# Transformer layer: spatial gating, retention, then PEER product-key experts

A Trainium2 kernel in raw Bass, and a series of changes to it. Each change is traced through the code, then its result is given.

The kernel runs 512 tokens as four tiles through a projection and mixing stage, a first layer norm, a product-key expert layer and a second layer norm. `static_jobs` builds one list that TensorE and ScalarE walk to its end and the Vector engine walks up to `FRONT`; each matrix job fills a PSUM bank, and `full[b]` and `free[b]` hand that bank to its consumer and back. The first two tiles fetch 256 expert rows through six-slot rings `urow` and `vrow`: GpSimd issues the indirect DMAs, `product_row` takes the dots, and `add_row` adds the weighted rows 32 trips later. The other two tiles are computed densely over all expert blocks, streamed through `dring` and gated in `X`, with sums kept in `acc`. Named semaphores such as `s_h`, `s_gel`, `s_vadd` and `s_zn` order the remaining hand-offs between engines.

## The inputs

The reference program's inputs, by name, type and shape:

~~~text
x: float32 [1, 512, 1024]
w_in: float32 [1, 1024, 3072]
sgu_ln_w: float32 [1, 512]
sgu_ln_b: float32 [1, 512]
sgu_w_s: float32 [1, 4, 128, 128]
sgu_b: float32 [1, 4, 128]
ret_decay_fwd: float32 [1, 4]
ret_decay_bwd: float32 [1, 4]
ret_gn_w: float32 [1, 512]
w_out: float32 [1, 1024, 1024]
ln1_w: float32 [1, 1024]
ln1_b: float32 [1, 1024]
peer_w_q: float32 [1, 1024, 2048]
peer_sub_keys: float32 [1, 8, 2, 128, 128]
peer_u: float32 [1, 16384, 1024]
peer_v: float32 [1, 16384, 1024]
ln2_w: float32 [1, 1024]
ln2_b: float32 [1, 1024]
~~~

## The kernel

This version passes the check below. Parts that the changes do not touch are left out, as marked.

~~~python
import numpy as np
import concourse.bass as bass
from concourse import mybir
from contextlib import ExitStack
P = 128
SEQ, D = 512, 1024
NT = SEQ // P
KC = D // P
GW = 512
HEADS = 4
PH, TOPK, NK = 8, 16, 128
RING = 6
TILE0 = 4
ZSTAT_ROW = 272
GATHERED = 2
GUNITS = GATHERED * PH
DENSE = (NT - GATHERED) * P
HALF = NK // 2
DPAIRS = 4
FILL = list(range(16, HALF)) + list(range(16))
ROWS = GUNITS * TOPK
GROUPS = DENSE // 8
LAG = 2 * TOPK
EARLY = 4
EARLY_STEP = 16 * EARLY // GROUPS
LATE = HALF // 2 - EARLY
ROUND_ROW = 84
FIRST_ROWS = 9
CHOICES_ROW = 24
LATER_CHOICES = {ROUND_ROW + 1: 7, ROUND_ROW + 6: 8, ROUND_ROW + 12: 9, ROUND_ROW + 18: 10, ROUND_ROW + 24: 11, ROUND_ROW + 90: 12}
QUARTER = HALF // 2
TEAMS = DENSE // 16
SPREAD = ((1, 0), (1, 1))
def team_rows(r, s):
    first = {(0, 1): ROUND_ROW + 1, (1, 0): ROUND_ROW + 31, (1, 1): ROUND_ROW + 61}[r, s]
    return [first + m * 15 // 8 for m in range(TEAMS)]
def teams_after(n):
    return [(r, s, m) for r, s in SPREAD for m, row in enumerate(team_rows(r, s)) if row == n]
def products_after(n):
    return [k for k in range(HALF // 2) if n == team_rows(1, 1)[0] + (k + 2) * 15 // 8]
def sequence(r, n):
    if n < HALF:
        return n if r == 0 else HALF + n - 2 * LATE if n >= 2 * LATE else 2 * HALF + 2 * EARLY + n
    return 2 * HALF * r + n + (2 * EARLY if r == 0 else 0)
SEQUENCE = sorted((sequence(r, n), r, n) for r in range(2) for n in range(0, 2 * HALF, 2))
def chosen_before(n):
    units = [LATER_CHOICES[n]] if n in LATER_CHOICES else []
    if n % TOPK == 2 and n // TOPK + 2 < GUNITS and n // TOPK + 2 not in LATER_CHOICES.values():
        units.append(n // TOPK + 2)
    if n >= CHOICES_ROW and (n - CHOICES_ROW) % 2 == 0 and (n - CHOICES_ROW) // 2 < DENSE // P * PH:
        units.append(GUNITS + (n - CHOICES_ROW) // 2)
    return units
BATCH = 4
WIDE = 4
PAIRS = WIDE * TOPK + (TOPK - WIDE) * WIDE
HEAD_ORDER = list(range(TILE0, PH)) + list(range(TILE0))
ALPHA = 2.0 ** 0.25
EPS = 1e-5
SCALE = float(P) ** -0.5
STRIP = 2 * SEQ - P
NEG = -3.0e38
PIECES = 2
GATE_SCALE = 2.0 ** 14
GV, GU, GQ, GK, GRV, GG = range(6)
GROUP_COL = {GV: 512, GU: 0, GQ: 1024, GK: 1536, GRV: 2048, GG: 2560}
WRING = 4
WPART = 4
def static_jobs():
    jobs = []
    def add(kind, *arg, by):
        jobs.append((kind, arg, by))
    def split(g, *parts):
        for c in parts:
            jobs.append(("split", (g, c), None))
    def transposed(t):
        add("xT", t, 0, by="dve")
        add("xT", t, 1, by="dve")
# ... lines 78 to 109 left out
    def score(h):
        for m in range(NT):
            add("score", h, m, by="dve")
# ... lines 113 to 124 left out
    add("read", 3, by="dve")
    jobs.append(("norm", (3,), None))
    add("outA", 0, 0, by="dve")
    add("outA", 0, 1, by="dve")
    for h in range(HEADS):
        add("rT", h, by="act")
    front = len(jobs)
    for kind, *arg in (("out", 0, 0), ("out", 0, 1), ("outA", 1, 0), ("hT", 0, 0), ("hT", 0, 1),
                       ("query0", 0), ("keys0", 0), ("query0", 1), ("keys0", 1), ("outA", 1, 1),
                       ("out", 1, 0), ("out", 1, 1), ("out", 2, 0), ("out", 2, 1), ("query0", 2), ("keys0", 2),
                       ("out", 3, 0), ("dnorm", 2), ("out", 3, 1), ("query0", 3), ("keys0", 3),
                       ("hT", 1, 0), ("hT", 1, 1), ("hT", 2, 0), ("hT", 2, 1), ("dnorm", 3), ("hT", 3, 0),
                       ("hT", 3, 1)):
        if kind == "dnorm":
            jobs.append((kind, tuple(arg), None))
            continue
        add(kind, *arg, by="dve" if kind == "outA" or kind == "out" and arg[0] < GATHERED else "act")
    for t in range(GATHERED):
        jobs.append(("scale", (t,), None))
    for n in range(PH):
        if n == 4:
            jobs.append(("gelu", (0,), None))
        add("query", n, 0, by="act")
        if n:
            add("keys", n - 1, 0, by="act")
        add("query", n, 1, by="act")
        if n:
            add("keys", n - 1, 1, by="act")
    add("keys", PH - 1, 0, by="act")
    add("keys", PH - 1, 1, by="act")
    during = {(0, 2): 1, (0, 12): 2, (0, 26): 3, (1, 4): 8, (1, 11): 9, (1, 20): 10}
    def dense_first_half(r):
        for n in range(LATE if r == 1 else HALF // 2):
            if r == 1 and n < TEAMS:
                add("team", 1, 1, n, by="act")
                if n + 1 < TEAMS:
                    jobs.append(("onehot", (1, n + 1), None))
            add("act", r, n, by="act" if r == 0 else "dve")
            if (r, n) in during:
                jobs.append(("gelu", (during[r, n],), None))
            if (r, n) == (0, 21):
                jobs.append(("gates", (), None))
            if (r, n) == (0, 26):
                add("selT", 0, by="act")
                add("selT", 1, by="act")
    def gate_round():
        waiting = []
        for n in range(GROUPS):
            jobs.append(("half", (n,), None))
            while waiting and waiting[0] <= EARLY_STEP * (n - 1):
                add("act", 1, LATE + waiting.pop(0) // 16 - 1, by="dve")
            add("gate", n, by="dve")
            jobs.append(("early", (n,), None))
            if EARLY_STEP * (n + 1) // 16 > EARLY_STEP * n // 16:
                waiting.append(EARLY_STEP * (n + 1) // 16 * 16)
        for done in waiting:
            add("act", 1, LATE + done // 16 - 1, by="dve")
# ... lines 182 to 231 left out
def layer(nc, x, w_in, sgu_ln_w, sgu_ln_b, sgu_w_s, sgu_b, decay_fwd, decay_bwd, gn_w, w_out, ln1_w, ln1_b,
# ... lines 233 to 238 left out
    ALU, ACT = mybir.AluOpType, mybir.ActivationFunctionType
    AX = mybir.AxisListType
    JOBS, USED, FRONT = static_jobs()
    BANK = {(kind,) + arg: (b, n) for kind, arg, _, b, n in JOBS}
    TEAM = [("team",) + rs + (m,) for rs in SPREAD for m in range(TEAMS)]
    TEAM0 = {rs: k * TEAMS for k, rs in enumerate(SPREAD)}
    ctx = ExitStack()
    with ctx:
        def sb(name, shape, dt=f32):
            return ctx.enter_context(nc.sbuf_tensor(name, shape, dt))
        def sem(name):
            return ctx.enter_context(nc.semaphore(name))
        def parts(name, shape):
            with nc.sbuf_tensor(name, shape, f32r) as view:
                return view
# ... lines 254 to 263 left out
        def w_lo(g):
            return wparts[:, 2 * (g % 2), :, :]
        def w_hi(g):
            return wparts[:, 2 * (g % 2) + 1, :, :]
        def w_full(g):
            return wring[:, 2 * (g % 2), :, :]
# ... lines 270 to 274 left out
        S = pool_mem[:, 0:8192]
# ... lines 276 to 279 left out
        X = pool_mem[:, 4096:20480].rearrange("p (i n) -> p i n", i=HALF)
# ... lines 281 to 301 left out
        xT1 = xT[:, :, :].rearrange("p k n -> p (k n)")
        hT = xT1.rearrange("p (a k n) -> p a k n", a=2, k=KC)
        dring = [y[:, 2048:4096], big[:, 6 * D:8 * D], big[:, 14 * D:16 * D], xT1[:, 0:2048]]
        ohj = wr[:, :].bitcast(f16).rearrange("p (b q n t) -> p b q n t", b=2, q=2, t=4)
        lookd = wr[:, :].bitcast(bf16)
        ohi = sb("ohi", [P, 2, 2, PIECES, HALF, 4], f16)
        grid = sb("grid", [P, NK, 4], f16)
        table = sb("table", [P, TOPK, TOPK], bf16)
        work = sb("work", [P, 512])
        lookg = work[:, 0:256].bitcast(bf16)
        ohi16 = ohi[:].rearrange("p b q c n t -> p b (q c n t)").rearrange(
            "p b (q c n t) -> p b q c n t", q=4, c=PIECES, t=4)
        alpha_ident = ohi[:].rearrange("p b q c n t -> p (b q c n t)")[:, 0:2 * P].bitcast(f32)
        eq16 = work[:, 0:256].bitcast(f16).rearrange("p (q n t) -> p q n t", q=4, t=4)
        eqi = [work[:, 256 * k:256 * k + 256].bitcast(f16).rearrange("p (q n t) -> p q n t", q=2, t=4)
               for k in range(2)]
        ident = sb("ident", [P, P])
        zstat = sb("zstat", [P, 5, 2])
        zsum, zmean, zvar, zscale, zshift = (zstat[:, k, :] for k in range(5))
        zsq = [pool_mem[:, 4096 + a * D:4096 + (a + 1) * D] for a in range(2)]
        iota = sb("iota", [P, NK])
        dec = sb("dec", [P, 10, 2 * HEADS])
        ln_cols = dec[:, 0:2, :]
        dense_sum, dense_sq = (dec[:, 2 + k, 0:4].rearrange("p (a c) -> p a c", a=2) for k in range(2))
        dense_part, dense_mean, dense_var, dense_r, dense_shift = (dec[:, 4 + k, 0:2] for k in range(5))
        st = sb("st", [P, 8, 6])
# ... lines 328 to 347 left out
        dsum = sb("dsum", [P, 2 * PH])
        selT = sb("selT", [P, 2, DENSE], f16)
        pieces = sb("pieces", [P, DENSE // 4, PIECES, 4], f16)
        gateT = [work[:, 256:512], work[:, 0:256]]
        early_acts = [xh[:, GATHERED * D + 512 * k:GATHERED * D + 512 * k + 512] for k in range(EARLY)]
        ps = ctx.enter_context(nc.psum_tensor("ps", [P, 8, 512], f32))
        acc = [ps[:, 2 * k:2 * k + 2, :].rearrange("p a n -> p (a n)") for k in range(2)]
        full = [sem(f"bank_full{b}") for b in range(8)]
        free = [sem(f"bank_free{b}") for b in range(8)]
        s_x = [sem(f"x_loaded{t}") for t in range(NT)]
        s_w = [[sem(f"weights_loaded{s}_{c}") for c in range(WPART)] for s in range(2)]
        s_whi, s_gvlo, s_wlo = sem("weights_hi_ready"), sem("weights_gv_lo_ready"), sem("weights_lo_ready")
        s_wo = [sem(f"w_out_loaded{s}") for s in range(2)]
# ... lines 361 to 377 left out
        s_hz = sem("dense_h_normalised")
        s_h, s_hT, s_y = sem("h_ready"), sem("hT_ready"), sem("y_started")
        s_wq = [sem(f"wq_loaded{s}") for s in range(2)]
        s_wqd = sem("wq_used")
        s_qh, s_sc = sem("query_ready"), sem("key_scores_ready")
        s_qh0, s_sc0 = sem("query0_ready"), sem("key_scores0_ready")
        s_best, s_exp = sem("best_ready"), sem("exp_ready")
        s_idx = sem("indices_ready")
        s_u = [sem(f"urow_gathered{s}") for s in range(RING)]
        s_v = [sem(f"vrow_gathered{s}") for s in range(RING)]
        s_dot, s_gel, s_vadd = sem("dots_done"), sem("gelu_ready"), sem("vrows_added")
        s_blk = [sem(f"blocks_loaded{s}") for s in range(DPAIRS)]
        s_vblkd = sem("v_block_used")
        s_chosen, s_off, s_dexp = sem("dense_chosen"), sem("offsets_ready"), sem("dense_exp_ready")
        s_gates, s_selT = sem("gates_ready"), sem("selT_ready")
        s_oh, s_ohl = sem("onehots_ready"), sem("last_eight_onehots_ready")
        s_ohq = sem("last_four_onehots_ready")
        s_act, s_wgtd = sem("dense_gelu_ready"), sem("dense_weights_ready")
# ... lines 396 to 406 left out
        def w_low(engine, g, c):
            ks = slice(c * KC // WPART, (c + 1) * KC // WPART)
            return engine.tensor_tensor(w_lo(g)[:, ks, :], w_full(g)[:, ks, :], w_hi(g)[:, ks, :].bitcast(f32),
                                        ALU.subtract)
        block = ctx.enter_context(nc.Block())
        @block.sync
        def _(sp):
            def load_group(g, parts=range(WPART)):
                if g >= 2:
                    sp.wait_ge(s_wdone, g - 1)
                c0, n = GROUP_COL[g], KC // WPART
                for c in parts:
                    sp.dma_start(w_full(g)[:, c * n:(c + 1) * n, :], w_in3[:, c * n:(c + 1) * n, c0:c0 + GW]
                                 ).then_inc(s_w[g % 2][c], 16)
            def load_x(t):
                sp.dma_start(xh[:, t * D:(t + 1) * D], x[0, t * P:(t + 1) * P, :]).then_inc(s_x[t], 16)
            load_x(0)
            load_group(GV, (0,))
# ... lines 425 to 448 left out
            sp.wait_ge(s_strip, HEADS)
            sp.dma_start(ln_cols, ln1_cols).then_inc(s_lncol, 16)
            sp.wait_ge(s_scored, 1)
            for n, h in enumerate(list(range(TILE0)) + HEAD_ORDER):
# ... lines 453 to 482 left out
            for t in range(GATHERED, NT):
                for half in range(2):
                    sp.wait_ge(s_zout, 2 * (t - GATHERED) + half + 1)
                    c = half * 512
                    sp.dma_start(out3[:, t, c:c + 512], xh[:, t * D + c:t * D + c + 512]).then_inc(s_out, 16)
            sp.wait_ge(s_out, 32 * NT)
        @block.gpsimd
        def _(pool):
            nc.gpsimd.memset(ident[:], 0.0).then_inc(s_const, 1)
            nc.gpsimd.iota(iota[:], pattern=[[1, NK]], base=0, channel_multiplier=0,
                           allow_small_or_imprecise_dtypes=True).then_inc(s_const, 1)
            pool.wait_ge(s_const, 2)
            nc.gpsimd.affine_select(out=ident[:], in_=ident[:], compare_op=ALU.not_equal, fill=1.0, base=0,
                                    pattern=[[-1, P]], channel_multiplier=1).then_inc(s_const, 1)
            for g in range(GU, GG + 1):
                for c in range(WPART):
                    pool.wait_ge(s_whi, WPART * g + c + 1)
                    w_low(nc.gpsimd, g, c).then_inc(s_wlo, 1)
                if g == GK:
                    pool.wait_ge(s_mix, HEADS)
                    nc.gpsimd.iota(ahead, pattern=[[1, STRIP]], base=-(SEQ - P), channel_multiplier=-1,
                                   allow_small_or_imprecise_dtypes=True).then_inc(s_const, 1)
            pool.wait_ge(s_gain, 64)
            for t in range(NT):
                pool.wait_ge(s_gate, t + 1)
                nc.gpsimd.tensor_tensor(gate[:, t, :], gate[:, t, :], gains[:, 2, :], ALU.mult).then_inc(s_gg, 1)
            pool.wait_ge(s_gg, NT)
            for h in range(HEADS):
                pool.wait_ge(s_norm, h + 1)
                o = rnorm[:, h, :].rearrange("p (c n) -> p c n", c=NT)
                nc.gpsimd.tensor_tensor(o, o, gate[:, :, h * P:(h + 1) * P], ALU.mult).then_inc(s_rn, 1)
            pool.wait_ge(s_rT, HEADS)
            def gather_u(n):
                u, e = divmod(n, TOPK)
                if e == 0:
                    pool.wait_ge(s_idx, u + 1)
                if n >= RING:
                    pool.wait_ge(s_dot, n - RING + 1)
                nc.gpsimd.indirect_dma_start(urow[n % RING], None, peer_u2,
                                             bass.IndirectOffsetOnAxis(ap=idx[:, u, e:e + 1], axis=0)
                                             ).then_inc(s_u[n % RING], 16)
            def gather_v(n):
                u, e = divmod(n, TOPK)
                if n == 0:
                    pool.wait_ge(s_wdone, 8)
                if n >= RING:
                    pool.wait_ge(s_vadd, n - RING + 1)
                nc.gpsimd.indirect_dma_start(vrow[n % RING], None, peer_v2,
                                             bass.IndirectOffsetOnAxis(ap=idx[:, u, e:e + 1], axis=0)
                                             ).then_inc(s_v[n % RING], 16)
            for n in range(ROWS + LAG):
                if n < ROWS:
                    gather_u(n)
                if n >= LAG:
                    gather_v(n - LAG)
        @block.scalar
        def _(act):
            A = nc.scalar
            def copy(dst, src):
                return A.activation(dst, src, ACT.Copy)
            def exps(u):
                act.wait_ge(s_best, u + 1)
                A.activation(best[:, u, :], best[:, u, :], ACT.Exp, bias=negmax[:, u:u + 1],
                             accum_out=esum[:, u:u + 1]).then_inc(s_exp, 1)
            act.wait_ge(s_const, 3)
            A.activation(alpha_ident, ident[:], ACT.Copy, scale=ALPHA).then_inc(s_alpha, 1)
            A.activation(dots[:, 0, 0:1], ident[:, 0:1], ACT.Gelu)
            for kind, arg, by, b, n in JOBS:
                if kind == "scale":
                    t = arg[0]
                    act.wait_ge(s_h, 2 * t + 2)
                    A.activation(acc_rows[t], xh[:, t * D:(t + 1) * D], ACT.Copy, scale=ALPHA).then_inc(s_y, 1)
                    continue
                if kind in ("early", "expert"):
                    continue
                if kind == "dnorm":
                    a = arg[0] - GATHERED
                    act.wait_ge(s_hstat, a + 1)
                    for half in range(2):
                        z = xh[:, arg[0] * D + half * 512:arg[0] * D + half * 512 + 512]
                        A.activation(z, z, ACT.Identity, scale=dense_r[:, a:a + 1], bias=dense_shift[:, a:a + 1])
                        A.drain().then_inc(s_hz, 1)
                    continue
                if kind == "half":
                    n_ = arg[0]
                    if n_ >= 2:
                        b, n = BANK["gate", n_ - 2]
                        act.wait_ge(full[b], n + 1)
                    four = ohj[:, n_ % 2, 1]
                    for t in range(4):
                        c = 8 * n_ + 4 + t
                        A.activation(four[:, :, t], iota[:], ACT.Abs, bias=minus_key[:, c:c + 1])
                    A.drain()
                    A.activation(four, four, ACT.Relu, bias=1.0, scale=-1.0).then_inc(s_ohq, 1)
                    continue
                if kind == "onehot":
# ... lines 579 to 616 left out
                elif kind == "gu":
                    A.activation(mixT[:, arg[0], :], bank, ACT.Gelu).then_inc(free[b], 1)
                    A.drain().then_inc(s_gu, 1)
                    if arg[0] == 3:
                        act.wait_ge(s_adec, 1)
                        A.activation(dec[:, 3, :], dec[:, 2, :], ACT.Exp, scale=-1.0).then_inc(s_edec, 1)
                elif kind == "qkT":
                    w, t = arg
# ... lines 625 to 633 left out
                elif kind == "rg":
                    A.activation(gate[:, arg[0], :], bank, ACT.Silu).then_inc(free[b], 1)
                    A.drain().then_inc(s_gate, 1)
                elif kind == "rT":
                    copy(mixT[:, 4 + arg[0], :], bank).then_inc(free[b], 1)
                    A.drain().then_inc(s_rT, 1)
                elif kind == "out":
                    t, half = arg
                    a = t - GATHERED
                    A.activation(xh[:, t * D + half * 512:t * D + half * 512 + 512], bank, ACT.Copy,
                                 accum_out=dense_sum[:, a, half:half + 1])
                    if half == 1:
                        A.drain()
                        A.activation(dense_part[:, a:a + 1], dense_sum[:, a, 0:1], ACT.Copy, scale=-1.0 / D)
                        A.drain()
                        A.activation(dense_mean[:, a:a + 1], dense_sum[:, a, 1:2], ACT.Identity, scale=-1.0 / D,
                                     bias=dense_part[:, a:a + 1])
                        A.drain()
                        for c in range(2):
                            b_, _ = BANK["out", t, c]
                            A.activation(ps[:, b_, :], ps[:, b_, :], ACT.Square, bias=dense_mean[:, a:a + 1],
                                         accum_out=dense_sq[:, a, c:c + 1]).then_inc(free[b_], 1)
                        A.drain().then_inc(s_hvar, 1)
                elif kind == "hT" and arg[0] >= GATHERED:
                    t, half = arg
                    if t == GATHERED and half == 0:
                        act.wait_ge(s_lncol, 16)
                    for i in range(4):
                        k = 4 * half + i
                        last = A.activation(hT[:, 1, k, (t - GATHERED) * P:(t - GATHERED + 1) * P], bank4[:, i, :],
                                            ACT.Identity, scale=ln_cols[:, 0, k:k + 1], bias=ln_cols[:, 1, k:k + 1])
                    last.then_inc(free[b], 1)
                    A.drain().then_inc(s_hT, 1)
                elif kind == "hT":
                    t, half = arg
                    copy(hT[:, t // 2, 4 * half:4 * half + 4, (t % 2) * P:(t % 2 + 1) * P], bank4).then_inc(free[b], 1)
                    A.drain().then_inc(s_hT, 1)
                elif kind == "query0":
                    h = arg[0]
                    copy(qh0[:, h % 2, :, :], bank4[:, 0:2, :]).then_inc(free[b], 1)
                    A.drain().then_inc(s_qh0, 1)
                elif kind == "keys0":
                    h = arg[0]
                    copy(S4[:, 0, 2 * h:2 * h + 2, :], bank4[:, 0:2, :]).then_inc(free[b], 1)
# ... lines 678 to 683 left out
                elif kind == "keys":
                    n_, p = arg
                    h = HEAD_ORDER[n_]
                    t0 = 0 if h >= TILE0 else 1
                    copy(S4[:, t0:, 2 * h + p, :], bank4[:, t0:, :]).then_inc(free[b], 1)
                    A.drain().then_inc(s_sc, 1)
                elif kind == "act" and arg[0] == 0:
                    n_ = arg[1]
                    i = FILL[2 * n_]
                    if i == 0:
                        act.wait_ge(s_chosen, 2 * PH)
                    if i == 48:
                        act.wait_ge(s_h, 2 * GATHERED)
                    A.activation(X[:, i:i + 2, :], bank.rearrange("p (i n) -> p i n", i=2), ACT.Gelu
                                 ).then_inc(free[b], 1)
                    if n_ == HALF // 2 - 1:
                        A.drain().then_inc(s_act, 1)
                elif kind == "act" and arg[1] >= LATE:
                    A.activation(early_acts[arg[1] - LATE], bank, ACT.Gelu).then_inc(free[b], 1)
# ... lines 703 to 705 left out
                elif kind == "team":
# ... lines 707 to 709 left out
                    A.activation(X[:, QUARTER * s:QUARTER * (s + 1), 16 * m:16 * m + 16],
                                 bank.rearrange("p (t i) -> p i t", t=16), ACT.Copy,
                                 scale=1.0 / GATE_SCALE).then_inc(free[b], 1)
                    if m == TEAMS - 1:
                        A.drain().then_inc(s_gx, 1)
                elif kind == "selT":
                    a = arg[0]
                    copy(selT[:, 0:2, a * P:(a + 1) * P], bank4[:, 0:2, :])
                    copy(gateT[0][:, a * P:(a + 1) * P], bank4[:, 2, :]).then_inc(free[b], 1)
                    A.drain().then_inc(s_selT, 1)
                    if a == 1:
                        A.activation(minus_key, selT[:, 1, :], ACT.Copy, scale=-1.0)
                        A.drain()
            act.wait_ge(s_vdone, 1)
            for a in range(2):
                z = xh[:, (GATHERED + a) * D:(GATHERED + a + 1) * D]
                A.activation(z, acc[a], ACT.Copy, accum_out=zsum[:, a:a + 1])
                A.drain()
                A.activation(zmean[:, a:a + 1], zsum[:, a:a + 1], ACT.Copy, scale=-1.0 / D)
                A.drain()
                A.activation(zsq[a], z, ACT.Square, bias=zmean[:, a:a + 1], accum_out=zvar[:, a:a + 1])
            A.drain().then_inc(s_zvar, 1)
            act.wait_ge(s_zstat, 1)
            for a in range(2):
                z = xh[:, (GATHERED + a) * D:(GATHERED + a + 1) * D]
                for c in (0, 512):
                    A.activation(z[:, c:c + 512], z[:, c:c + 512], ACT.Identity, scale=zscale[:, a:a + 1],
                                 bias=zshift[:, a:a + 1]).then_inc(s_zn, 1)
            for t in range(GATHERED):
                for half in range(2):
                    act.wait_ge(s_ln2, 2 * t + half + 1)
                    c = half * 512
                    act.dma_start(out3[:, t, c:c + 512], acc_rows[t][:, c:c + 512]).then_inc(s_out, 16)
        @block.vector
        def _(dve):
            V = nc.vector
# ... lines 746 to 822 left out
            for kind, arg, by, b, n in JOBS[:FRONT]:
# ... lines 824 to 837 left out
                if kind == "norm":
# ... lines 839 to 841 left out
                    for g in (h - 1, h):
                        b_ = BANK["read", g][0]
                        for c in range(NT):
                            i = NT * (g % 2) + c
                            last = V.tensor_scalar(rnorm[:, g, c * P:(c + 1) * P], ps[:, b_, c * P:(c + 1) * P],
                                                   mv[:, i, 0:1], r[:, i:i + 1], ALU.subtract, ALU.mult)
                        last.then_inc(free[b_], 1)
                        fence().then_inc(s_norm, 1)
                if by != "dve" or kind == "outA":
# ... lines 851 to 865 left out
                elif kind == "mix":
                    h = arg[0]
                    bias = gains[:, 3, h * P:(h + 1) * P].unsqueeze(1).broadcast_to([P, NT, P])
                    t4 = tmp[:, h, :].rearrange("p (c n) -> p c n", c=NT)
                    V.tensor_tensor(t4, bank4, bias, ALU.add).then_inc(free[b], 1)
                    dve.wait_ge(s_gu, h + 1)
                    fence()
# ... lines 873 to 909 left out
            def residual(t, half):
                b, n = BANK["out", t, half]
                if half == 0:
                    dve.wait_ge(s_x[t], 32)
                dve.wait_ge(full[b], n + 1)
                z = xh[:, t * D + half * 512:t * D + half * 512 + 512]
                V.scalar_tensor_tensor(z, z, ALPHA, ps[:, b, :], ALU.mult, ALU.add).then_inc(free[b], 1)
            def first_norm(t, known=0):
                fence()
                layer_norm(xh[:, t * D:(t + 1) * D], lnp[:, 0, :], lnp[:, 1, :], s_h, known).then_inc(s_h, 1)
            def dense_norm(t):
                a = t - GATHERED
                var = dense_var[:, a:a + 1]
                dve.wait_ge(s_hvar, a + 1)
                V.tensor_tensor(var, dense_sq[:, a, 0:1], dense_sq[:, a, 1:2], ALU.add)
                fence()
                V.tensor_scalar(var, var, 1.0 / D, None, ALU.mult)
                r = rstd(var, 1)
                V.tensor_copy(dense_r[:, a:a + 1], r)
                V.tensor_tensor(dense_shift[:, a:a + 1], dense_mean[:, a:a + 1], r, ALU.mult)
                fence().then_inc(s_hstat, 1)
            def top16(src, values, index, spare):
                V.max(values[:, 0:8], src)
                fence()
                V.max_index(index[:, 0:8], values[:, 0:8], src)
                V.match_replace(spare, values[:, 0:8], src, NEG)
                fence()
                V.max(values[:, 8:16], spare)
                fence()
                V.max_index(index[:, 8:16], values[:, 8:16], spare)
# ... lines 940 to 954 left out
            def positions():
                p = posb[:, 0, :, :]
                V.tensor_scalar(posab[:, 0, 0, :], pos[:, BATCH, :], 4, None, ALU.logical_shift_right)
                V.tensor_scalar(posab[:, 0, 1, :], pos[:, BATCH, :], 15, None, ALU.bitwise_and)
                fence()
                V.tensor_copy(p, posab[:, 0])
# ... lines 961 to 1008 left out
            def choose_dense(n):
                i, a = divmod(n, 2)
                h = HEAD_ORDER[i]
                dve.wait_ge(s_sc, 2 * i + 2)
                choose(S4[:, GATHERED + a, 2 * h:2 * h + 2, :], gated[:, a * PH + h, :], n % BATCH, True)
                fence().then_inc(s_chosen, 1)
                if n % BATCH == BATCH - 1:
                    pruned_positions()
                    look_up(slice(0, BATCH), lookd,
                            lambda s: sel[:, s % 2, :, HEAD_ORDER[(n - BATCH + 1 + s) // 2], :])
            def dense_offsets():
                V.tensor_copy(dsum[:], gated[:, :, 0])
                fence()
                V.tensor_tensor(gated[:], gated[:], dsum[:].unsqueeze(2).broadcast_to([P, 2 * PH, TOPK]),
                                ALU.subtract).then_inc(s_off, 1)
            def dense_gates():
                dve.wait_ge(s_dexp, 1)
                V.tensor_reduce(dsum[:], gated[:], AX.X, ALU.add)
                fence()
                V.tensor_scalar(dsum[:], dsum[:], 1.0 / GATE_SCALE, None, ALU.mult)
                fence()
                V.reciprocal(dsum[:], dsum[:])
                fence()
                V.tensor_tensor(gated[:], gated[:], dsum[:].unsqueeze(2).broadcast_to([P, 2 * PH, TOPK]),
                                ALU.mult).then_inc(s_gates, 1)
            def product_row(n):
                u, e = divmod(n, TOPK)
                dve.wait_ge(s_u[n % RING], 16 * (1 + n // RING))
                V.tensor_tensor_reduce(out=urow[n % RING], in0=urow[n % RING],
                                       in1=xh[:, u // PH * D:(u // PH + 1) * D], scale=1.0, scalar=0.0,
                                       op0=ALU.mult, op1=ALU.add, accum_out=dots[:, u % 4, e:e + 1]).then_inc(s_dot, 1)
            def weights(u):
                dve.wait_ge(s_exp, u + 1)
                V.reciprocal(rsum[:, u:u + 1], esum[:, u:u + 1])
                fence()
                dve.wait_ge(s_gel, u + 1)
                V.scalar_tensor_tensor(wgt[:, u % 2, :], dots[:, u % 4, :], rsum[:, u:u + 1], best[:, u, :],
                                       ALU.mult, ALU.mult)
                fence()
            def add_row(n):
                u, e = divmod(n, TOPK)
                t = u // PH
                if n == 0:
                    dve.wait_ge(s_y, GATHERED)
                if e == 0:
                    weights(u)
                dve.wait_ge(s_v[n % RING], 16 * (1 + n // RING))
                V.scalar_tensor_tensor(acc_rows[t], vrow[n % RING], wgt[:, u % 2, e:e + 1], acc_rows[t],
                                       ALU.mult, ALU.add).then_inc(s_vadd, 1)
                fence()
            def both(part, width):
                return part.unsqueeze(1).broadcast_to([P, 2, width, 4])
            def spread(row, n, width):
                return selT[:, row, 8 * n:8 * n + 8].rearrange("p (q t) -> p q t", q=2).unsqueeze(2).broadcast_to(
                    [P, 2, width, 4])
            def first_key(n):
                V.tensor_tensor(eqi[n % 2], spread(0, n, HALF), both(grid[:, 0:HALF, :], HALF), ALU.is_equal)
# ... lines 1066 to 1092 left out
            def gate_pieces():
                for c in range(PIECES):
                    piece = pieces[:, :, c, :]
                    whole, rest = (gateT[k % 2].rearrange("p (g t) -> p g t", t=4) for k in (c, c + 1))
                    V.tensor_copy(piece, whole)
                    if c < PIECES - 1:
                        fence()
                        V.tensor_tensor(rest, whole, piece, ALU.subtract)
                    fence()
            def dense_weights(n):
                b, used_ = BANK["gate", n]
                dve.wait_ge(full[b], used_ + 1)
                if n == 0:
                    dve.wait_ge(s_act, 1)
                x3 = X[:, :, 8 * n:8 * n + 8]
                V.scalar_tensor_tensor(x3, ps[:, b, :].rearrange("p (t i) -> p i t", t=8), 1.0 / GATE_SCALE, x3,
                                       ALU.mult, ALU.mult).then_inc(free[b], 1)
            def gated_gelu(n):
                b, _ = BANK["act", 1, n]
                if n % TEAMS == 0:
                    dve.wait_ge(s_gx, n // TEAMS + 1)
                x3 = X[:, 2 * n:2 * n + 2, :]
                if n >= LATE:
                    dve.wait_ge(s_early, n - LATE + 1)
                    V.tensor_tensor(x3, early_acts[n - LATE].rearrange("p (i n) -> p i n", i=2), x3, ALU.mult
                                    ).then_inc(s_earlyd, 1)
                    return
                dve.wait_ge(s_gl, n + 1)
                V.tensor_tensor(x3, ps[:, b, :].rearrange("p (i n) -> p i n", i=2), x3, ALU.mult).then_inc(free[b], 1)
            def dense_scale():
                dve.wait_ge(s_zvar, 1)
                V.tensor_scalar(zvar[:], zvar[:], 1.0 / D, None, ALU.mult)
                r = rstd(zvar[:], 2)
                V.tensor_copy(zscale[:], r)
                V.tensor_tensor(zshift[:], zmean[:], r, ALU.mult)
                fence().then_inc(s_zstat, 1)
            def dense_outputs():
                for k in range(4):
                    dve.wait_ge(s_zn, k + 1)
                    z = xh[:, (2 * GATHERED + k) * 512:(2 * GATHERED + k + 1) * 512]
                    c = slice(k % 2 * 512, (k % 2 + 1) * 512)
                    V.tensor_tensor(z, z, lnp2[:, 0, c], ALU.mult)
                    fence()
                    V.tensor_tensor(z, z, lnp2[:, 1, c], ALU.add).then_inc(s_zout, 1)
            def finish(z):
                return layer_norm(z, lnp2[:, 0, :], lnp2[:, 1, :], s_ln2)
# ... lines 1139 to 1155 left out
            for n in range(ROWS + LAG):
# ... lines 1157 to 1176 left out
                for r, s, m in teams_after(n):
                    team_rows_of(r, s, m)
                for k in products_after(n):
                    gated_gelu(k)
                if FIRST_ROWS <= n < ROWS:
                    product_row(n)
                if n >= LAG:
                    add_row(n - LAG)
                if n == ZSTAT_ROW:
                    dense_scale()
                if n == PH * TOPK + LAG:
                    dve.wait_ge(s_ln, 64)
                    finish(acc_rows[0]).then_inc(s_ln2, 1)
                    fence()
            dense_outputs()
            finish(acc_rows[1]).then_inc(s_ln2, 1)
        @block.tensor
        def _(pe):
            T = nc.tensor
            def product(dst, lhs, rhs, n):
                for i in range(n):
                    last = T.matmul(dst, lhs(i), rhs(i), start=(i == 0), stop=(i == n - 1))
                return last
# ... lines 1200 to 1215 left out
            def project_tokens(dst, g, t):
                return project(dst, g, t == 0, lambda x_, k: x_[:, t, k, :], lambda w_, k: w_[:, k, :])
            def group(half):
                pe.wait_ge(s_wo[half], 16)
                return wring[:, 2 + half, :, :]
            xhi4 = xhi.rearrange("p k (t n) -> p t k n", t=NT)
            def bank_of(k):
                return ps[:, k, :].rearrange("p (c n) -> p c n", c=4)
            def block_of(r, n):
                pair, side = divmod(sequence(r, n), 2)
                pe.wait_ge(s_blk[pair % DPAIRS], 16 * (1 + pair // DPAIRS))
                return dring[pair % DPAIRS][:, side * D:(side + 1) * D]
            pe.wait_ge(s_const, 3)
            for kind, arg, by, b, n in JOBS:
# ... lines 1230 to 1355 left out
                elif kind == "hT":
                    t, half = arg
                    if t < GATHERED:
                        pe.wait_ge(s_h, 2 * t + half + 1)
                    else:
                        pe.wait_ge(s_hz, 2 * (t - GATHERED) + half + 1)
                    for i in range(4):
                        k = 4 * half + i
                        last = T.transpose(bank4[:, i, :], xh[:, t * D + k * P:t * D + (k + 1) * P], ident[:])
                elif kind == "query0":
                    h = arg[0]
                    pe.wait_ge(s_wq[h % 2], 16 * (h // 2 + 1))
                    for p in range(2):
                        for k in range(KC):
                            if h == 0 and p == 0 and k % 4 == 0:
                                pe.wait_ge(s_hT, k // 4 + 1)
                            last = T.matmul(bank4[:, p, :], wq[:, h % 2, k, p * P:(p + 1) * P], hT[:, 0, k, 0:P],
                                            start=(k == 0), stop=(k == KC - 1))
# ... lines 1374 to 1381 left out
                elif kind == "query":
# ... lines 1383 to 1385 left out
                    if p == 0:
                        pe.wait_ge(s_wq[n_ % 2], 16 * (n_ // 2 + 1))
                        if i_ == 0:
                            pe.wait_ge(s_hT, 2 * NT)
                    product(bank[:, t0 * P:256], lambda k: wq[:, n_ % 2, k, p * P:(p + 1) * P],
                            lambda k: hT[:, 0, k, t0 * P:], KC)
# ... lines 1392 to 1406 left out
                elif kind == "selT":
                    a = arg[0]
                    if a == 0:
                        pe.wait_ge(s_alpha, 1)
                        for k in range(4):
                            pe.wait_ge(free[k], USED[k])
                            for i in range(4):
                                T.matmul(bank_of(k)[:, i, :],
# ... lines 1415 to 1444 left out
                last.then_inc(full[b], 1)
                if kind == "query0" or (kind == "query" and arg[1] == 1):
                    T.drain().then_inc(s_wqd, 1)
                if used:
                    T.drain().then_inc(s_wdone, 1)
                if kind == "out" and arg == (NT - 1, 1):
                    T.drain().then_inc(s_wdone, 2)
                if kind == "score" and arg == (HEADS - 1, NT - 1):
                    T.drain().then_inc(s_scored, 1)
            T.drain().then_inc(s_vdone, 1)
_INS = ["x", "w_in", "sgu_ln_w", "sgu_ln_b", "sgu_w_s", "sgu_b", "ret_decay_fwd", "ret_decay_bwd", "ret_gn_w",
        "w_out", "ln1_w", "ln1_b", "peer_w_q", "peer_sub_keys", "peer_u", "peer_v", "ln2_w", "ln2_b"]
def kernel(**inputs):
    import numpy as _np
    import concourse.bacc as _bacc
    from concourse import mybir as _mybir
    from concourse.bass_utils import run_bass_kernel_spmd as _run
    nc = _bacc.Bacc("TRN2", target_bir_lowering=False, num_devices=1, dynamic_dma_scratch_size=8192)
    arrays, args = {}, []
    for name in _INS:
        a = _np.ascontiguousarray(inputs[name])
        arrays[f"in_{name}_dram"] = a
        args.append(nc.dram_tensor(f"in_{name}_dram", a.shape, _mybir.dt.from_np(a.dtype), kind="ExternalInput").ap())
    half = P // 2
    inv = _np.float32(10000.0) ** (-_np.arange(half, dtype=_np.float32) / _np.float32(half))
    ang = _np.arange(SEQ, dtype=_np.float32)[:, None] * inv[None, :].astype(_np.float32)
    table = _np.stack([_np.cos(ang), _np.sin(ang)], axis=1).astype(_np.float32)
    table = _np.ascontiguousarray(table.reshape(NT, P, 2, half).transpose(1, 0, 2, 3))
    arrays["rope_dram"] = table
    args.append(nc.dram_tensor("rope_dram", table.shape, _mybir.dt.float32, kind="ExternalInput").ap())
    columns = _np.stack([inputs[name][0].reshape(KC, P).T for name in ("ln1_w", "ln1_b")], axis=1)
    arrays["ln1_columns_dram"] = _np.ascontiguousarray(columns)
    args.append(nc.dram_tensor("ln1_columns_dram", columns.shape, _mybir.dt.float32, kind="ExternalInput").ap())
    blocks = _np.ascontiguousarray(inputs["peer_u"][0].reshape(NK, NK, KC, P).transpose(0, 3, 2, 1))
    pairs = (blocks, inputs["peer_v"][0].reshape(NK, NK, D))
    for name, table in zip(("u_pairs_dram", "v_pairs_dram"), pairs):
        table = _np.ascontiguousarray(table.reshape(HALF, 2, P, D).transpose(0, 2, 1, 3).reshape(HALF, P, 2 * D))
        arrays[name] = table
        args.append(nc.dram_tensor(name, table.shape, _mybir.dt.float32, kind="ExternalInput").ap())
    out = nc.dram_tensor("out_dram", (1, SEQ, D), _mybir.dt.float32, kind="ExternalOutput").ap()
    layer(nc, *args, out)
    r = _run(nc, [arrays], core_ids=[0])
    return r.results[0]["out_dram"]
~~~

## The check

Each version is built for the chip and then run in the instruction-level simulator with its race detector on. The run must end, and the outputs must be finite and agree with the reference within bounds. A version can fail by a data race (a PSUM bank conflict among them), a semaphore race, a deadlock, NaN or inf, wrong values, a read of memory that it has not written, or a refusal by the build. The simulator fills memory that was never written with NaN and refuses most reads of bytes that still belong to an earlier tile.

## Change 1, to the kernel above

~~~diff
--- before.py
+++ after.py
@@ -11,7 +11,9 @@
 PH, TOPK, NK = 8, 16, 128
 RING = 6
 TILE0 = 4
-ZSTAT_ROW = 272
+ZSTAT_ROW = 264
+ZOUT_ROW = 270
+SUM_ROW = 284
 GATHERED = 2
 GUNITS = GATHERED * PH
 DENSE = (NT - GATHERED) * P
@@ -21,6 +23,7 @@
 ROWS = GUNITS * TOPK
 GROUPS = DENSE // 8
 LAG = 2 * TOPK
+TAIL_ROWS = list(range(229, 251, 2))
 EARLY = 4
 EARLY_STEP = 16 * EARLY // GROUPS
 LATE = HALF // 2 - EARLY
@@ -311,6 +314,7 @@
         lookg = work[:, 0:256].bitcast(bf16)
         ohi16 = ohi[:].rearrange("p b q c n t -> p b (q c n t)").rearrange(
             "p b (q c n t) -> p b q c n t", q=4, c=PIECES, t=4)
+        diag = wr[:, 0:4 * P].rearrange("p (s n) -> p s n", s=4)
         alpha_ident = ohi[:].rearrange("p b q c n t -> p (b q c n t)")[:, 0:2 * P].bitcast(f32)
         eq16 = work[:, 0:256].bitcast(f16).rearrange("p (q n t) -> p q n t", q=4, t=4)
         eqi = [work[:, 256 * k:256 * k + 256].bitcast(f16).rearrange("p (q n t) -> p q n t", q=2, t=4)
@@ -351,6 +355,7 @@
         gateT = [work[:, 256:512], work[:, 0:256]]
         early_acts = [xh[:, GATHERED * D + 512 * k:GATHERED * D + 512 * k + 512] for k in range(EARLY)]
         ps = ctx.enter_context(nc.psum_tensor("ps", [P, 8, 512], f32))
+        tail_acc = ps[:, 4:6, :].rearrange("p a n -> p (a n)")
         acc = [ps[:, 2 * k:2 * k + 2, :].rearrange("p a n -> p (a n)") for k in range(2)]
         full = [sem(f"bank_full{b}") for b in range(8)]
         free = [sem(f"bank_free{b}") for b in range(8)]
@@ -386,6 +391,8 @@
         s_u = [sem(f"urow_gathered{s}") for s in range(RING)]
         s_v = [sem(f"vrow_gathered{s}") for s in range(RING)]
         s_dot, s_gel, s_vadd = sem("dots_done"), sem("gelu_ready"), sem("vrows_added")
+        s_wgt, s_diag = sem("row_weights_ready"), sem("weight_diagonal_ready")
+        s_pv = sem("vrow_in_psum")
         s_blk = [sem(f"blocks_loaded{s}") for s in range(DPAIRS)]
         s_vblkd = sem("v_block_used")
         s_chosen, s_off, s_dexp = sem("dense_chosen"), sem("offsets_ready"), sem("dense_exp_ready")
@@ -525,8 +532,10 @@
                 u, e = divmod(n, TOPK)
                 if n == 0:
                     pool.wait_ge(s_wdone, 8)
-                if n >= RING:
-                    pool.wait_ge(s_vadd, n - RING + 1)
+                if n - RING in TAIL_ROWS:
+                    pool.wait_ge(s_pv, TAIL_ROWS.index(n - RING) + 1)
+                elif n >= RING:
+                    pool.wait_ge(s_vadd, n - RING + 1 - sum(m < n - RING for m in TAIL_ROWS))
                 nc.gpsimd.indirect_dma_start(vrow[n % RING], None, peer_v2,
                                              bass.IndirectOffsetOnAxis(ap=idx[:, u, e:e + 1], axis=0)
                                              ).then_inc(s_v[n % RING], 16)
@@ -720,6 +729,14 @@
                     if a == 1:
                         A.activation(minus_key, selT[:, 1, :], ACT.Copy, scale=-1.0)
                         A.drain()
+            def diagonals(u):
+                act.wait_ge(s_wgt, u - GUNITS + 3)
+                for k, m in enumerate(TAIL_ROWS):
+                    if m // TOPK == u:
+                        if k >= 4:
+                            act.wait_ge(s_pv, k - 3)
+                        A.activation(diag[:, k % 4, :], ident[:], ACT.Copy,
+                                     scale=wgt[:, u % 2, m % TOPK:m % TOPK + 1]).then_inc(s_diag, 1)
             act.wait_ge(s_vdone, 1)
             for a in range(2):
                 z = xh[:, (GATHERED + a) * D:(GATHERED + a + 1) * D]
@@ -729,12 +746,14 @@
                 A.drain()
                 A.activation(zsq[a], z, ACT.Square, bias=zmean[:, a:a + 1], accum_out=zvar[:, a:a + 1])
             A.drain().then_inc(s_zvar, 1)
+            diagonals(GUNITS - 2)
             act.wait_ge(s_zstat, 1)
             for a in range(2):
                 z = xh[:, (GATHERED + a) * D:(GATHERED + a + 1) * D]
                 for c in (0, 512):
                     A.activation(z[:, c:c + 512], z[:, c:c + 512], ACT.Identity, scale=zscale[:, a:a + 1],
                                  bias=zshift[:, a:a + 1]).then_inc(s_zn, 1)
+            diagonals(GUNITS - 1)
             for t in range(GATHERED):
                 for half in range(2):
                     act.wait_ge(s_ln2, 2 * t + half + 1)
@@ -1052,6 +1071,8 @@
                     dve.wait_ge(s_y, GATHERED)
                 if e == 0:
                     weights(u)
+                    if u >= GUNITS - 2:
+                        fence().then_inc(s_wgt, 1)
                 dve.wait_ge(s_v[n % RING], 16 * (1 + n // RING))
                 V.scalar_tensor_tensor(acc_rows[t], vrow[n % RING], wgt[:, u % 2, e:e + 1], acc_rows[t],
                                        ALU.mult, ALU.add).then_inc(s_vadd, 1)
@@ -1180,15 +1201,20 @@
                     gated_gelu(k)
                 if FIRST_ROWS <= n < ROWS:
                     product_row(n)
-                if n >= LAG:
+                if n >= LAG and n - LAG not in TAIL_ROWS:
                     add_row(n - LAG)
+                if n == ZOUT_ROW:
+                    dense_outputs()
+                if n == SUM_ROW:
+                    dve.wait_ge(s_pv, len(TAIL_ROWS))
+                    V.tensor_tensor(acc_rows[1], tail_acc, acc_rows[1], ALU.add)
+                    fence()
                 if n == ZSTAT_ROW:
                     dense_scale()
                 if n == PH * TOPK + LAG:
                     dve.wait_ge(s_ln, 64)
                     finish(acc_rows[0]).then_inc(s_ln2, 1)
                     fence()
-            dense_outputs()
             finish(acc_rows[1]).then_inc(s_ln2, 1)
         @block.tensor
         def _(pe):
@@ -1452,6 +1478,15 @@
                 if kind == "score" and arg == (HEADS - 1, NT - 1):
                     T.drain().then_inc(s_scored, 1)
             T.drain().then_inc(s_vdone, 1)
+            for k in (4, 5):
+                pe.wait_ge(free[k], USED[k])
+            for k, m in enumerate(TAIL_ROWS):
+                pe.wait_ge(s_diag, k + 1)
+                pe.wait_ge(s_v[m % RING], 16 * (1 + m // RING))
+                for half in range(2):
+                    last = T.matmul(ps[:, 4 + half, :], diag[:, k % 4, :], vrow[m % RING][:, half * 512:(half + 1) * 512],
+                                    start=(k == 0), stop=(k == len(TAIL_ROWS) - 1))
+                last.then_inc(s_pv, 1)
 _INS = ["x", "w_in", "sgu_ln_w", "sgu_ln_b", "sgu_w_s", "sgu_b", "ret_decay_fwd", "ret_decay_bwd", "ret_gn_w",
         "w_out", "ln1_w", "ln1_b", "peer_w_q", "peer_sub_keys", "peer_u", "peer_v", "ln2_w", "ln2_b"]
 def kernel(**inputs):
~~~

This change moves eleven of the last `vrow` additions from `add_row` to matmuls of ScalarE-built `diag` tiles into `tail_acc`, and schedules `dense_scale` and `dense_outputs` earlier. Two things are to be checked: whether the waits on `s_wgt`, `s_diag`, `s_pv`, `s_zstat` and `s_zn` can all be met in each engine's program order, and whether `gather_v` refills a `vrow` slot only after its last reader.

`TAIL_ROWS` holds rows 229 to 249, six in unit 14 and five in unit 15. `weights(14)` and `weights(15)` run at rows 224 and 240, which `add_row` still takes, so `s_wgt` is 1 at `n` = 256 and 2 at 272. ScalarE raises `s_zvar`, then builds six diagonals; the last two wait for `s_pv` 1 and 2, rows 229 and 231, whose slots rows 223 and 225 free. `dense_scale` at 264 comes after the last `products_after` row, 206, and after the last dot, at 255, so its wait for `s_zvar` needs no later Vector row of these; it raises `s_zstat`, and `dense_outputs` at 270 takes four `s_zn`. Gathers through row 240 need `s_pv` 3, within those six. `diagonals(15)` brings `s_diag` to 11, so `SUM_ROW` 284 gets `s_pv` 11. No wait closes a circle.

In `gather_v`, row 235 waits for `s_pv` 1 and row 255 for 11. `s_pv` rides on each row's second matmul; the Trainium skill's page "TensorE: Matmul & The Clock Gate" states that matmuls complete in program order. Row 236 reuses row 230's slot and waits for 231 - 1 = 230 additions, exactly those through row 230. Each refill follows its last reader.

Verdict: it passes the check.

Result: the version passed the check.

## Change 2, on top of change 1

~~~diff
--- before.py
+++ after.py
@@ -23,7 +23,7 @@
 ROWS = GUNITS * TOPK
 GROUPS = DENSE // 8
 LAG = 2 * TOPK
-TAIL_ROWS = list(range(229, 251, 2))
+TAIL_ROWS = list(range(230, 252, 2))
 EARLY = 4
 EARLY_STEP = 16 * EARLY // GROUPS
 LATE = HALF // 2 - EARLY
~~~

This change shifts `TAIL_ROWS`, the rows accumulated through `diag` and `tail_acc`, from the odd rows 229 to 249 to the even rows 230 to 250. Two things are to be checked: whether `gather_v` waits on the right count of `s_pv` or `s_vadd` for each `vrow` slot, and whether `weights(u)` runs and `s_wgt` is raised for each unit that `diagonals` serves.

The tail rows are 230, 232 and so on to 250. `gather_v(236)` reuses row 230's slot and waits for `s_pv` 1. `gather_v(237)` reuses row 231's slot and waits for 232 - 1 = 231 additions, those through row 231. These counts match the readers.

`weights(u)` and the `s_wgt` increment sit in `add_row` under `if e == 0:`. Row 224 is still added, so `s_wgt` becomes 1. Row 240 is 15 * 16, so its `e` is 0, but `n - LAG not in TAIL_ROWS` skips `add_row(240)`. `weights(15)` never runs, while `diagonals(15)` waits for 15 - 16 + 3 = 2.

ScalarE stops with five diagonals built, rows 230 to 238. TensorE brings `s_pv` to 5 and waits for `s_diag` 6. `gather_v(246)` needs row 240's slot, so `s_pv` 6, and GpSimd stops. The Vector engine then waits at row 247 for a gather never issued. Rows 241, 243 and 245 also use unit 13's weights from `wgt[:, 1, :]`, but the run halts before any output is compared.

Verdict: it deadlocks.

Result: the version deadlocked.

~~~text
DeadlockException: Deadlock detected!
simulate(): machine quiescent with 6 timeline(s) still parked — deadlock:
  Core 0: ACT is stuck at I-3755 (EventSemaphore, just before kernel.py:738): row_weights_ready (Sem195) is 1 and must be >= 2. Everything found on this core that adds to it has run; DVE I-7549 (Drain, just before kernel.py:1077) is the last in program order.
  Core 0: PE is stuck at I-12970 (EventSemaphore, just before kernel.py:1487): weight_diagonal_ready (Sem196) is 5 and must be >= 6. ACT I-3756 (Activation, kernel.py:738) would add 1, but comes 1 instruction after I-3755, where ACT is stuck; 5 more instructions would add to it.
[cut]
~~~

## Change 3, to the kernel above

This one passes the check and is taken as given; later changes start from it.

~~~diff
--- before.py
+++ after.py
@@ -164,7 +164,7 @@
                 jobs.append(("gelu", (during[r, n],), None))
             if (r, n) == (0, 21):
                 jobs.append(("gates", (), None))
-            if (r, n) == (0, 26):
+            if (r, n) == (0, 29):
                 add("selT", 0, by="act")
                 add("selT", 1, by="act")
     def gate_round():
~~~

## Change 4, on top of change 3

~~~diff
--- before.py
+++ after.py
@@ -555,14 +555,6 @@
                     continue
                 if kind in ("early", "expert"):
                     continue
-                if kind == "dnorm":
-                    a = arg[0] - GATHERED
-                    act.wait_ge(s_hstat, a + 1)
-                    for half in range(2):
-                        z = xh[:, arg[0] * D + half * 512:arg[0] * D + half * 512 + 512]
-                        A.activation(z, z, ACT.Identity, scale=dense_r[:, a:a + 1], bias=dense_shift[:, a:a + 1])
-                        A.drain().then_inc(s_hz, 1)
-                    continue
                 if kind == "half":
                     n_ = arg[0]
                     if n_ >= 2:
@@ -637,33 +629,6 @@
                 elif kind == "rT":
                     copy(mixT[:, 4 + arg[0], :], bank).then_inc(free[b], 1)
                     A.drain().then_inc(s_rT, 1)
-                elif kind == "out":
-                    t, half = arg
-                    a = t - GATHERED
-                    A.activation(xh[:, t * D + half * 512:t * D + half * 512 + 512], bank, ACT.Copy,
-                                 accum_out=dense_sum[:, a, half:half + 1])
-                    if half == 1:
-                        A.drain()
-                        A.activation(dense_part[:, a:a + 1], dense_sum[:, a, 0:1], ACT.Copy, scale=-1.0 / D)
-                        A.drain()
-                        A.activation(dense_mean[:, a:a + 1], dense_sum[:, a, 1:2], ACT.Identity, scale=-1.0 / D,
-                                     bias=dense_part[:, a:a + 1])
-                        A.drain()
-                        for c in range(2):
-                            b_, _ = BANK["out", t, c]
-                            A.activation(ps[:, b_, :], ps[:, b_, :], ACT.Square, bias=dense_mean[:, a:a + 1],
-                                         accum_out=dense_sq[:, a, c:c + 1]).then_inc(free[b_], 1)
-                        A.drain().then_inc(s_hvar, 1)
-                elif kind == "hT" and arg[0] >= GATHERED:
-                    t, half = arg
-                    if t == GATHERED and half == 0:
-                        act.wait_ge(s_lncol, 16)
-                    for i in range(4):
-                        k = 4 * half + i
-                        last = A.activation(hT[:, 1, k, (t - GATHERED) * P:(t - GATHERED + 1) * P], bank4[:, i, :],
-                                            ACT.Identity, scale=ln_cols[:, 0, k:k + 1], bias=ln_cols[:, 1, k:k + 1])
-                    last.then_inc(free[b], 1)
-                    A.drain().then_inc(s_hT, 1)
                 elif kind == "hT":
                     t, half = arg
                     copy(hT[:, t // 2, 4 * half:4 * half + 4, (t % 2) * P:(t % 2 + 1) * P], bank4).then_inc(free[b], 1)
@@ -693,7 +658,7 @@
                     if i == 0:
                         act.wait_ge(s_chosen, 2 * PH)
                     if i == 48:
-                        act.wait_ge(s_h, 2 * GATHERED)
+                        act.wait_ge(s_h, 2 * NT)
                     A.activation(X[:, i:i + 2, :], bank.rearrange("p (i n) -> p i n", i=2), ACT.Gelu
                                  ).then_inc(free[b], 1)
                     if n_ == HALF // 2 - 1:
~~~

This change removes ScalarE's `dnorm`, `out` and dense-tile `hT` branches and raises the `s_h` count awaited before `X` row 48 is written to `2 * NT`. Two things are to be checked: whether `s_h` receives `2 * NT` increments before that wait must end, and whether the `dnorm` and `out` entries in `JOBS` have code that raises `s_hz`, `s_hvar` and `free`.

`first_norm` signals `s_h` twice per tile, and TensorE's `hT` uses those counts only for `t < GATHERED`, up to 4. Tiles 2 and 3 take the `dense_norm`, `s_hstat`, `s_hz` path instead, and the Vector program is untouched. So `s_h` ends at 4, and `act.wait_ge(s_h, 2 * NT)` asks for 8. That wait belongs to first-half job 16, where `FILL[32]` is 48, behind all `out`, `hT` and `query` jobs in the list, so it is a second fault that ScalarE does not reach.

`JOBS` still marks `out` 2 and 3 as "act" and still holds `dnorm`, but ScalarE has no branch for either. The removed `out` branch was the only raiser of `s_hvar`, and its `Square` activations did `.then_inc(free[b_], 1)`. `dense_norm(2)` therefore waits for `s_hvar` 1 against 0, and the Vector engine stops.

TensorE fills the banks of `out` 2, which are never released, and blocks on `free` at the next job that reuses one. ScalarE then waits on that bank's `full`. `s_hz`, needed by `hT` 2, has no raiser either. Nothing can move.

Verdict: it deadlocks.

Result: the version deadlocked.

~~~text
DeadlockException: Deadlock detected!
simulate(): machine quiescent with 6 timeline(s) still parked — deadlock:
  Core 0: DVE is stuck at I-4367 (TensorTensor, kernel.py:889): dense_h_variance_ready (Sem164) is 0 and must be >= 1. Nothing found on this core adds to it.
  Core 0: ACT is stuck at I-2710 (EventSemaphore, just before kernel.py:542): bank_full6 (Sem106) is 9 and must be >= 10. PE I-8763 (Matmult, kernel.py:1319) would add 1, but comes 10 instructions after I-8752, where PE is stuck; 35 more instructions would add to it.
  Core 0: SP is stuck at I-114 (DMACopy, kernel.py:455): wq_used (Sem172) is 3 and must be >= 4. PE I-8796 (Drain, just before kernel.py:1345) would add 1, but comes 40 instructions after I-8752, where PE is stuck; 8 more instructions would add to it.
[cut]
~~~
